# A change to a kernel

A Trainium2 kernel in Tile. Each change is traced through the code before it is run; then its result is given, and at the end why.

## The inputs

From the reference program:

~~~python
D_MODEL = 1024
BATCH = 1
SEQ = 256
DEPTH = 2
N_A_LAYERS = DEPTH // 2
N_B_LAYERS = DEPTH - N_A_LAYERS
DN_ALPHA = (2.0 * DEPTH) ** 0.25
DN_BETA = (8.0 * DEPTH) ** -0.25
LN_EPS = 1e-5
HEAD_NORM_EPS = 1e-6
MIX_WIDTH = D_MODEL
MEM_LEN = 256
MEM_HEADS = 4
MEM_HEAD_DIM = D_MODEL // 16
MEM_WIDTH = MEM_HEADS * MEM_HEAD_DIM
GLA_HEADS = 4
GLA_DV = (MIX_WIDTH - MEM_WIDTH) // GLA_HEADS
GLA_DK = GLA_DV // 2
GLA_GATE_RANK = 16
GLA_TAU = 16.0
GLA_CHUNK = 64
GLA_QK_WIDTH = GLA_HEADS * GLA_DK
GLA_V_WIDTH = GLA_HEADS * GLA_DV
DIL_PAIRS = ((128, 1), (512, 4), (2048, 16))
DIL_GROUPS = len(DIL_PAIRS)
DIL_SLOTS = 6
DIL_HEAD_DIM = (MIX_WIDTH - MEM_WIDTH) // DIL_SLOTS
DIL_BLOCK = 128
DIL_Q_WIDTH = DIL_GROUPS * DIL_SLOTS * DIL_HEAD_DIM
DIL_KV_WIDTH = DIL_SLOTS * DIL_HEAD_DIM
PEER_N_KEYS = 128
PEER_EXPERTS = PEER_N_KEYS * PEER_N_KEYS
PEER_HEADS = 8
PEER_TOPK = 16
PEER_QDIM = 256
PEER_HALF = PEER_QDIM // 2
PEER_TOKEN_BLOCK = 128
A_IN_WIDTH = A_M1
def setup_inputs(seed=0):
    out = dict(first_inputs(seed))
    for name, value in second_inputs(seed + 1).items():
        if name != "x":
            out[name + "_2"] = value
    return out
def setup_inputs(seed=0):
    import zlib
    import numpy as np
    out = dict(_drawn_inputs(seed))
    spreads = {}
    factors = {'a_b_gate': 6.52,
     'a_norm_g': 4.709,
     'nsa_cmp_pos_k_2': 24.504,
     'nsa_cmp_pos_v_2': 24.417,
     'nsa_cmp_w1_k_2': 3.265,
     'nsa_cmp_w2_k_2': 3.28,
     'moe_b_grp_2': 25.906,
     'moe_b_rt_2': 20.159}
    for name, (base, spread) in spreads.items():
        noise = np.random.default_rng([zlib.crc32(name.encode()), seed]).standard_normal(out[name].shape)
        drawn = base * np.exp(spread * noise) if base else spread * noise
        out[name] = jnp.asarray(drawn.astype(out[name].dtype))
    for name, factor in factors.items():
        out[name] = (out[name] * factor).astype(out[name].dtype)
    return out
~~~

## The kernel

This version passes the check below. Parts that the changes do not touch are left out, as marked.

~~~python
import math
from contextlib import ExitStack
import numpy as np
import concourse.bass as bass
import concourse.tile as tile
from concourse import mybir
F32 = mybir.dt.float32
F32R = mybir.dt.float32r
BF16 = mybir.dt.bfloat16
I32 = mybir.dt.int32
U32 = mybir.dt.uint32
AF = mybir.ActivationFunctionType
ALU = mybir.AluOpType
AX = mybir.AxisListType
D = 1024
S = 256
ALPHA = math.sqrt(2.0)
LN_EPS = 1e-5
HEAD_EPS = 1e-6
NEG = -1.0e30
RAW_N = 2048
PIECE_N = 1024
def panels(widths):
    out = []
    for c, w in enumerate(widths):
        kk = min(8, PIECE_N // w)
        k = 0
        while k < 8:
            n = min(kk, 8 - k)
            out.append((c, k, n, w))
            k += n
    return out
def load_units(sizes):
    out, cur, tot = [], [], 0
    for i, n in enumerate(sizes):
        if tot + n > RAW_N:
            out.append(cur)
            cur, tot = [], 0
        cur.append(i)
        tot += n
    out.append(cur)
    return out
# ... lines 43 to 55 left out
GLA_W = {"q": [96] * 4, "k": [96] * 4, "v": [512, 256], "r": [512, 256], "m": [128] * 2}
B_Q = [128] * 18
B_M = [128] * 2
KV_K = [128] * 6
KV_V = [512, 256]
PQ_W = [128] * 16
AB_W = [512, 512, 280, 512, 512, 512]
SB_QK = [128] * 16
SB_V = [512, 512]
RT_W = [20]
# ... lines 66 to 110 left out
CONST_OFF, CONST = const_table()
CONST_EARLY = CONST_OFF["sel"][0]
# ... lines 113 to 175 left out
class Net:
    def __init__(self, nc, tc, a, out, ctx):
# ... lines 178 to 180 left out
        self.const = e(tc.tile_pool(name="const", bufs=1))
        self.state = e(tc.tile_pool(name="state", bufs=1))
        self.sraw = e(tc.tile_pool(name="sraw", bufs=3))
        self.shl = e(tc.tile_pool(name="shl", bufs=4))
        self.w4 = e(tc.tile_pool(name="w4", bufs=4))
        self.sm = e(tc.tile_pool(name="sm", bufs=4))
        self.ps_mm = e(tc.tile_pool(name="ps_mm", bufs=4, space=bass.MemoryType.PSUM))
        self.ps_acc = e(tc.tile_pool(name="ps_acc", bufs=4, space=bass.MemoryType.PSUM))
        self.dram = e(tc.tile_pool(name="dram", bufs=1, space=bass.MemoryType.DRAM))
    def t(self, pool, shape, dt, tag, **k):
        self.n += 1
        return pool.tile(shape, dt, name=f"{tag}_{self.n}", tag=tag, **k)
    def mm(self):
        return self.t(self.ps_mm, [128, 512], F32, "mm")
    def acc(self):
        return self.t(self.ps_acc, [128, 512], F32, "acc")
    def small(self, n, tag, dt=F32, shape=None):
        return self.t(self.sm, shape or [128, n], dt, tag)
    def constants(self):
        nc = self.nc
        n = CONST_EARLY
        c = self.t(self.const, [128, n], F32, "c")
        nc.sync.dma_start(c, self.a["c"][:, 0:n])
        def col(k):
            o, w = CONST_OFF[k]
            return c[:, o : o + w]
        self.ident, self.iota = col("ident"), col("iota")
        self.tri, self.up, self.ntril = col("tri"), col("up"), col("ntril")
        self.identb = self.t(self.const, [128, 128], BF16, "identb")
        nc.vector.tensor_copy(self.identb, self.ident)
        self.causal = self.t(self.const, [128, 128], BF16, "causal")
        nc.vector.tensor_copy(self.causal, col("causal"))
        self.strict = self.t(self.const, [128, 128], BF16, "strict")
        nc.vector.tensor_copy(self.strict, col("strict"))
        self.trim = self.t(self.const, [128, 128], I32, "trim")
        nc.vector.tensor_scalar(self.trim, self.tri, 0.0, None, op0=ALU.is_gt)
        self.bias = {}
        for v in (LN_EPS, HEAD_EPS, 1.0):
            b = self.t(self.const, [128, 1], F32, "bias%d" % len(self.bias))
            nc.vector.memset(b, v)
            self.bias[v] = b
    def load_const(self, pool, key, dt=F32):
        o, w = CONST_OFF[key]
        r = self.t(pool, [128, w], F32, "cl_" + key)
        self.nc.sync.dma_start(r, self.a["c"][:, o : o + w])
        if dt == F32:
            return r
        b = self.t(pool, [128, w], dt, "clb_" + key)
        self.nc.vector.tensor_copy(b, r)
        return b
    def split_to(self, hi, lo, src):
        self.nc.scalar.copy(hi, src)
        self.nc.vector.tensor_tensor(lo, src, hi.bitcast(F32), op=ALU.subtract)
    def split(self, src, n):
        hi = self.t(self.shl, [128, PIECE_N], F32R, "hi")
        lo = self.t(self.shl, [128, PIECE_N], F32R, "lo")
        self.split_to(hi[:, :n], lo[:, :n], src)
        return hi, lo
    def raw(self):
        return self.t(self.sraw, [128, RAW_N], F32, "raw")
    def packed(self, name, widths):
        ps = panels(widths)
        off = 0
        for u in load_units([n * w for _, _, n, w in ps]):
            tot = sum(ps[i][2] * ps[i][3] for i in u)
            raw = self.raw()
            self.nc.sync.dma_start(
                raw[:, :tot], self.a[name][off : off + 128 * tot].rearrange("(p n) -> p n", p=128)
            )
            off += 128 * tot
            o = 0
            for i in u:
                c, k0, n, w = ps[i]
                hi, lo = self.split(raw[:, o : o + n * w], n * w)
                o += n * w
                for k in range(n):
                    yield c, k0 + k, hi[:, k * w : (k + 1) * w], lo[:, k * w : (k + 1) * w]
    def three(self, ps, l, r, start, stop, **k):
        mm = self.nc.tensor.matmul
        mm(ps, l[0], r[0], start=start, stop=False, **k)
        mm(ps, l[0], r[1], start=False, stop=False, **k)
        mm(ps, l[1], r[0], start=False, stop=stop, **k)
    def proj_tw(self, xT, name, widths, sink, first=False, between=None):
        late = []
        for c, k, hi, lo in self.packed(name, widths):
            if k == 0:
                ps = [self.mm(), self.mm()]
            w = widths[c]
            for t in range(2):
                args = (ps[t][:, :w], [z[:, k, t * 128 : (t + 1) * 128] for z in xT], (hi, lo), k == 0, k == 7)
                if t and first and c == 0:
                    late.append(args)
                else:
                    self.three(*args)
            if between and not late:
                between()
            if k == 7:
                while late:
                    self.three(*late.pop(0))
                sink(c, ps)
    def proj_wt(self, xT, name, widths, sink):
        for c, k, hi, lo in self.packed(name, widths):
            if k == 0:
                ps = self.mm()
            w = widths[c]
            self.three(ps[:w, :S], (hi, lo), [z[:, k, :] for z in xT], k == 0, k == 7)
            if k == 7:
                sink(c, ps)
    def hl(self, pool, n, tag):
        return [self.t(pool, [128, n, S], F32R, f"{tag}_{i}") for i in "hl"]
# ... lines 291 to 303 left out
    def residual_ln(self, x, y, idx, after):
        nc = self.nc
        gb = []
        for j in range(2):
            p = self.t(self.w4, [128, D], F32, "w4")
            nc.scalar.dma_start(p, self.a["ln"][idx[0] + j, idx[1] : idx[1] + 1, :].to_broadcast([128, D]))
            gb.append(p)
        for t in range(2):
            pre = self.t(self.w4, [128, D], F32, "w4")
            st = self.small(12, "st", shape=[128, 2, 6])
            for h in range(2):
                sl = slice(h * 512, (h + 1) * 512)
                nc.vector.scalar_tensor_tensor(
                    pre[:, sl], x[:, t, sl], ALPHA, y[t][h], op0=ALU.mult, op1=ALU.add
                )
                nc.vector.bn_stats(st[:, h], pre[:, sl])
            mv = self.small(2, "mv")
            nc.vector.bn_aggr(mv, st)
            sd = self.small(1, "sd")
            nc.scalar.activation(sd, mv[:, 1:2], AF.Sqrt, bias=self.bias[LN_EPS])
            nc.vector.scalar_tensor_tensor(pre, pre, mv[:, 0:1], gb[0], op0=ALU.subtract, op1=ALU.mult)
            rs = self.small(1, "rs")
            nc.vector.reciprocal(rs, sd)
            nc.vector.scalar_tensor_tensor(x[:, t, :], pre, rs, gb[1], op0=ALU.mult, op1=ALU.add)
            after(t)
    def rows(self, ap, r0):
        raw = self.raw()
        self.nc.sync.dma_start(
            raw.rearrange("p (j d) -> p j d", j=2), ap[r0 : r0 + 256].rearrange("(j p) d -> p j d", p=128)
        )
        for j in range(2):
            yield self.split(raw[:, j * D : (j + 1) * D], D)
    def row_mm(self, out, lt, w, first, last):
        for h in range(2):
            self.three(out[h], lt, [z[:, h * 512 : (h + 1) * 512] for z in w], first, last)
    def out_ln(self, x, cT, name, idx, pairs, after, between=None):
        bank = self.mm if between else self.acc
        y = [[bank(), bank()] for _ in range(2)]
        lhs = lambda k, t: [z[:, k, t * 128 : (t + 1) * 128] for z in cT]
        late = []
        for i, p in enumerate(pairs):
            for j, w in enumerate(self.rows(self.a[name], p * 256)):
                k, n = 2 * p + j, 2 * i + j
                self.row_mm(y[0], lhs(k, 0), w, n == 0, n == 7)
                late.append((k, n, w))
                if n < 4:
                    self.row_mm(y[1], lhs(k, 1), w, n == 0, n == 7)
                    late.pop()
                    if between:
                        between()
        for k, n, w in late:
            self.row_mm(y[1], lhs(k, 1), w, n == 0, n == 7)
        self.residual_ln(x, y, idx, after)
    def mem_kv(self, pool, l):
        km = self.t(pool, [128, 2, S], F32, "km")
        vm = self.t(pool, [128, 2, 256], F32, "vm")
        with self.tc.tile_pool(name=f"memT{l}", bufs=1) as p:
            mT = self.hl(p, 8, "memT")
            self.load_T("memT", mT)
            self.proj_wt(mT, f"mem_k{l}", [128, 128], lambda c, ps: self.nc.scalar.copy(km[:, c, :], ps[:, :S]))
            def sv(c, ps):
                for t in range(2):
                    self.nc.scalar.copy(vm[:, t, :], ps[t][:, :256])
            self.proj_tw(mT, f"mem_v{l}", [256], sv)
        return km, vm
    def load_T(self, name, hl, split=True):
        res = []
        for k in range(0, 8, 4):
            raw = self.raw()
            r = raw[:, : 4 * S].rearrange("p (k t) -> p k t", k=4)
            self.nc.sync.dma_start(r, self.a[name][:, k : k + 4, :])
            res.append(r)
            if split:
                self.split_to(hl[0][:, k : k + 4], hl[1][:, k : k + 4], r)
        return res
    def mem_attn(self, pool, l, qmT, cT):
        nc = self.nc
        kmT, vm = self.kv
        sc = 64 ** -0.5
        Ps = {}
        for half in range(2):
            r = slice(half * 64, half * 64 + 64)
            for t in range(2):
                tt = slice(t * 128, t * 128 + 128)
                ps = self.mm()
                for p in range(2):
                    nc.tensor.matmul(ps[:, p * S : (p + 1) * S], qmT[r, p, tt], kmT[r, p, :], start=True, stop=True)
                p3 = ps.rearrange("q (p m) -> q p m", p=2)
                mx = self.small(2, "mmx")
                nc.vector.tensor_reduce(mx, p3, axis=AX.X, op=ALU.max)
                nm = self.small(2, "mnm")
                nc.vector.tensor_scalar(nm, mx, -sc, None, op0=ALU.mult)
                P = self.t(self.w4, [128, 2, S], F32, "w4")
# ... lines 397 to 405 left out
                Ps[half, t] = P
        yield
        for half in range(2):
            r = slice(half * 64, half * 64 + 64)
            PT = self.t(pool, [128, 2, 2, S], F32, "memPT", bufs=1)
            for t in range(2):
                P = Ps[half, t]
# ... lines 413 to 429 left out
    def gla(self, xT, cT, ctx):
        nc = self.nc
        hg = self.hg
        pool = ctx.enter_context(self.tc.tile_pool(name="gla", bufs=1))
# ... lines 434 to 474 left out
        def sq(c, ps):
            nc.vector.scalar_tensor_tensor(qt[:, c], ps[:96, :S], sc, ebT[:, c], op0=ALU.mult, op1=ALU.mult)
        def sk(c, ps):
            nc.scalar.copy(kr[:, c], ps[:96, :S])
            nc.vector.tensor_tensor(kt[:, c], ps[:96, :S], nbT[:, c], op=ALU.mult)
# ... lines 480 to 482 left out
        def sgv(c, ps):
            for t in range(2):
                nc.scalar.copy(v[:, t, c * 512 : c * 512 + GLA_W["v"][c]], ps[t][:, : GLA_W["v"][c]])
# ... lines 486 to 492 left out
        for t in range(2):
# ... lines 494 to 497 left out
            A = pl([128, 4, 128], f"at{t}")
# ... lines 499 to 561 left out
        ma = self.mem_attn(pool, 0, qmT, cT)
        next(ma)
        def sr(c, ps):
            if c == 0:
                next(ma, None)
            w = GLA_W["r"][c]
            for t in range(2):
                r = pl([128, 512], "r", bufs=2)
                nc.scalar.activation(r[:, :w], ps[t][:, :w], AF.Silu)
                sl = slice(c * 512, c * 512 + w)
                nc.vector.tensor_tensor(mix[:, t, sl], mix[:, t, sl], r[:, :w], op=ALU.mult)
                self.to_T(mix, cT, k0=4 * c, n=w // 128, ts=(t,), src0=4 * c)
        self.proj_tw(xT, "gla_r", GLA_W["r"], sr)
    def dilated(self, xT, cT, ctx):
        nc = self.nc
        pool = ctx.enter_context(self.tc.tile_pool(name="dil", bufs=1))
# ... lines 578 to 584 left out
        def sv(c, ps):
            for t in range(2):
                nc.scalar.copy(v[:, t, c * 512 : c * 512 + KV_V[c]], ps[t][:, : KV_V[c]])
# ... lines 588 to 590 left out
        ma = self.mem_attn(pool, 1, qmT, cT)
        next(ma)
        sc = 128 ** -0.5
        def attend(s):
            res = []
            for t in range(2):
# ... lines 597 to 620 left out
                P = self.t(self.w4, [128, 3, 256], F32, "w4")
# ... lines 622 to 639 left out
        def combine(s, Pn):
            PT = pl([128, 3, 128], "PT", bufs=2)
# ... lines 642 to 654 left out
        def sq(c, ps):
            s, g = divmod(c, 3)
            nc.scalar.copy(qT[:, g * 6 + s], ps[:, :S])
            if c == 1:
                next(ma, None)
            if g == 2:
                pend.append((s, attend(s)))
                if len(pend) > 1:
                    combine(*pend.pop(0))
        self.proj_wt(xT, "b_q", B_Q, sq)
        combine(*pend.pop(0))
    def peer(self, l, x, xT, idx, ctx, after, R=10, SP=14):
        nc = self.nc
        pool = ctx.enter_context(self.tc.tile_pool(name=f"peer{l}", bufs=1))
# ... lines 669 to 675 left out
        def top16(src, n, best, where):
            nc.vector.max(best[:, 0:8], src)
            nc.vector.max_index(where[:, 0:8], best[:, 0:8], src)
            rep = self.small(128, "rep", shape=[128, 128])[:, :n]
            nc.vector.match_replace(rep, best[:, 0:8], src, -3.0e38)
            nc.vector.max(best[:, 8:16], rep)
            nc.vector.max_index(where[:, 8:16], best[:, 8:16], rep)
        def sq(hp, ps):
            q = pl([128, S], "q", bufs=3)
            nc.scalar.copy(q, ps[:, :S])
            s = self.acc()
            for t in range(2):
                nc.tensor.matmul(
                    s[:, t * 128 : (t + 1) * 128], q[:, t * 128 : (t + 1) * 128], sk[:, hp % 2, :], start=True, stop=True
                )
            for t in range(2):
                top16(s[:, t * 128 : (t + 1) * 128], 128, top[:, t, hp], tix[:, t, hp])
        gh = {}
        def first_H():
# ... lines 695 to 708 left out
            return g
        def hidden_w(c, between=lambda: None):
            for kh in range(2):
                raw = self.raw()
                nc.sync.dma_start(raw, self.a[f"peer_u{l}"][c, kh].rearrange("p k e -> p (k e)"))
                for i in range(2):
                    w = self.split(raw[:, i * 1024 : (i + 1) * 1024], 1024)
                    for k2 in range(2):
                        yield kh * 4 + i * 2 + k2, [z[:, k2 * 512 : (k2 + 1) * 512] for z in w]
                    between()
        def keep(c, src, f):
            g = pl([128, 4, S], "gs", bufs=2) if c < SP else pl([128, 4, S], "gh", bufs=R)
            for i in range(2):
                f(g[:, 2 * i : 2 * i + 2], src[i].rearrange("p (b t) -> p b t", b=2))
            if c < SP:
                nc.scalar.dma_start(Hd[c], g.rearrange("p b t -> p (b t)"))
            else:
                gh[c] = g
        def turn(g):
            ps = [self.mm(), self.mm()]
            for b in range(4):
                for t in range(2):
                    o = b % 2 * S + t * 128
                    nc.tensor.transpose(ps[b // 2][:, o : o + 128], g[:, t, b * 128 : (b + 1) * 128], self.ident)
            keep(0, ps, nc.scalar.copy)
        def H(c, between=lambda: None):
            ps = [self.mm(), self.mm()]
            for k, w in hidden_w(c, between):
                for b in range(4):
                    self.three(
                        ps[b // 2][:, b % 2 * S : (b % 2 + 1) * S], [z[:, b * 128 : (b + 1) * 128] for z in w],
                        [z[:, k] for z in xT], k == 0 and b % 2 == 0, k == 7, skip_group_check=True,
                    )
            keep(c, ps, lambda o, i: nc.scalar.activation(o, i, AF.Gelu))
        def back(c):
            gh[c] = pl([128, 4, S], "gh", bufs=R)
            nc.sync.dma_start(gh[c].rearrange("p b t -> p (b t)"), Hd[c])
# ... lines 746 to 749 left out
        def choose():
            for t in range(2):
                yield from pick(t)
            for t in range(2):
                yield from build_G(t)
        def pick(t):
            tv = top[:, t].rearrange("p (h a) i -> p h a i", a=2)
# ... lines 757 to 766 left out
            pos = pl([128, 8, 16], "pos", U32)
            yield 2.0
            for h in range(8):
                top16(cand[:, h], 72, best[:, h], pos[:, h])
                yield 2.0
            pf = pos.rearrange("p h k -> p (h k)")
            sh = pl([128, 3, 128], "sh", U32)
# ... lines 774 to 786 left out
            nc.vector.tensor_tensor(jb, pf, tmp, op=ALU.subtract)
            yield 2.0
            e = pl([128, 8, 16], "e")
            nc.vector.tensor_tensor(e, best, best[:, :, 0:1].to_broadcast([128, 8, 16]), op=ALU.subtract)
# ... lines 791 to 796 left out
            nc.vector.tensor_copy(tixf, tix[:, t])
            yield 2.0
            iab = work[:, :256].rearrange("p (a k) -> p a k", a=2)
            for a in range(2):
                for hh in range(2):
# ... lines 802 to 812 left out
                    nc.vector.tensor_reduce(iab[:, a, hh * 64 : (hh + 1) * 64], oh, axis=AX.X, op=ALU.add)
                    yield 2.0
            tt = slice(t * 128, (t + 1) * 128)
            ps = self.acc()
# ... lines 817 to 820 left out
            for i in (1, 2):
                nc.vector.tensor_scalar(slots[i + 2][:, tt], slots[i][:, tt], -1.0, None, op0=ALU.mult)
            yield 2.0
        iaT, ibT, gT, nibT, ngT = slots
        def build_G(t):
            for t0 in range(t * 128, (t + 1) * 128, 16):
                stage = pl([128, 128, 16], "at", bufs=2)
                for q in range(4):
# ... lines 829 to 848 left out
                    nc.scalar.copy(stage[:, :, 4 * q : 4 * q + 4], ps.rearrange("p (t a) -> p a t", t=4))
                    yield 1.2
                nc.scalar.dma_start(Gd[t0 // 16], stage.rearrange("p a t -> p (a t)"))
        at = {}
        G2 = []
        def prep(c):
            if c % 2 == 0:
                G2.append(pl([128, 16, 128], "G", bufs=2))
                nc.sync.dma_start(G2[-1], Gd[:, :, c * 64 : (c + 2) * 64].rearrange("k p f -> p k f"))
            G = G2[-1][:, :, c % 2 * 64 : (c % 2 + 1) * 64]
            g = gh.pop(c)
            g4 = g.rearrange("p a (k t) -> p a k t", k=16)
            nc.vector.tensor_tensor(g4, g4, G.rearrange("p k (a t) -> p a k t", a=4), op=ALU.mult)
            at[c] = pl([128, 2, 4, S], "at", F32R, bufs=2)
            self.split_to(at[c][:, 0], at[c][:, 1], g)
        out = []
        order = list(range(SP, 32)) + list(range(SP))
        def V(c):
            a = at.pop(c)
            if not out:
                out.extend([self.acc(), self.acc()] for _ in range(2))
            late = []
            for i in range(2):
                for j, w in enumerate(self.rows(self.a[f"peer_v{l}"], c * 512 + i * 256)):
                    b = i * 2 + j
                    for t in range(2):
                        args = (out[t], [a[:, z, b, t * 128 : (t + 1) * 128] for z in range(2)], w,
                                c == order[0] and b == 0, c == order[-1] and b == 3)
                        if t and c == order[-1]:
                            late.append(args)
                        else:
# ... lines 880 to 886 left out
        def drive():
            done[1] += step
            while done[0] < done[1]:
                u = next(gen, None)
                if u is None:
                    break
                done[0] += u
        for c in range(1, n1):
            H(c, drive)
        for _ in gen:
# ... lines 897 to 906 left out
    def scores(self, qT, kT, rows, gate):
        nc = self.nc
        sc = 64 ** -0.5
        res = []
        for t in range(2):
            tt = slice(t * 128, (t + 1) * 128)
            nk = 128 * (t + 1)
            per = 4 // (t + 1)
            P = self.t(self.w4, [128, 4, 256], F32, "w4")
            mx, nm, z, rz = [self.small(4, n) for n in ("cmx", "cnm", "cz", "crz")]
            banks = []
            for b in range(t + 1):
                ps = self.mm()
                p3 = ps.rearrange("q (j k) -> q j k", j=per)
                for i in range(per):
                    j = b * per + i
                    nc.tensor.matmul(p3[:, i], qT(j)[rows, tt], kT(j)[rows, :nk], start=i == 0, stop=False,
                                     skip_group_check=True)
                nc.tensor.matmul(
                    p3[:, :, nk - 128 : nk], self.identb, self.causal[:, None, :].to_broadcast([128, per, 128]),
                    start=False, stop=True, skip_group_check=True,
                )
                nc.vector.tensor_reduce(mx[:, b * per : (b + 1) * per], p3, axis=AX.X, op=ALU.max)
                banks.append(p3)
            nc.vector.tensor_scalar(nm, mx, -sc, None, op0=ALU.mult)
            for j in range(4):
                nc.scalar.activation(
                    P[:, j, :nk], banks[j // per][:, j % per], AF.Exp, bias=nm[:, j : j + 1], scale=sc,
                    accum_out=z[:, j : j + 1],
                )
            nc.vector.reciprocal(rz, z)
            if gate is not None:
                nc.vector.tensor_tensor(rz, rz, gate[t], op=ALU.mult)
            nc.vector.tensor_tensor(
                P[:, :, :nk], P[:, :, :nk], rz[:, :, None].to_broadcast([128, 4, nk]), op=ALU.mult
            )
            res.append(P)
        return res
    def turn(self, Ps, out):
        for t in range(2):
            for k in range(t + 1):
                pt = self.acc()
                for j in range(4):
                    self.nc.tensor.transpose(
                        pt[:, j * 128 : (j + 1) * 128], Ps[t][:, j, k * 128 : (k + 1) * 128], self.ident
                    )
                self.nc.scalar.copy(out[:, :, t + k, :], pt.rearrange("q (j t) -> q j t", j=4))
    def even(self, xT, cT, ctx):
        nc = self.nc
        pool = ctx.enter_context(self.tc.tile_pool(name="even", bufs=1))
# ... lines 957 to 984 left out
            r = pl([128, 2, 32], "r" + n)
            nc.vector.tensor_scalar(kk, ang, 1.0 / tau, quarter, op0=ALU.mult, op1=ALU.add)
            nc.vector.tensor_scalar(kk, kk, big, None, op0=ALU.add)
            nc.vector.tensor_scalar(kk, kk, big, None, op0=ALU.subtract)
            nc.vector.scalar_tensor_tensor(r, kk, -c1, ang, op0=ALU.mult, op1=ALU.add)
            nc.vector.scalar_tensor_tensor(r, kk, -c2, r, op0=ALU.mult, op1=ALU.add)
            nc.vector.scalar_tensor_tensor(r, kk, -c3, r, op0=ALU.mult, op1=ALU.add)
            pi32 = 3.1415925
            nc.vector.tensor_scalar(r, r, quarter * tau, pi32, op0=ALU.add, op1=ALU.min)
            nc.vector.tensor_scalar(r, r, -pi32, None, op0=ALU.max)
            nc.scalar.activation(r, r, AF.Sin)
            trig[n] = r
        nsin = pl([128, 2, 32], "nsin")
        nc.vector.tensor_scalar(nsin, trig["sin"], -1.0, None, op0=ALU.mult)
        def rope(ps, t, nh):
            n = nh * 64
            o = pl([128, 512], "rope", bufs=2)
            u = pl([128, 512], "ropeu", bufs=2)
            p4 = ps[:, :n].rearrange("p (h a d) -> p h a d", a=2, d=32)
            u4 = u[:, :n].rearrange("p (h a d) -> p h a d", a=2, d=32)
            nc.vector.tensor_tensor(
                o[:, :n].rearrange("p (h d) -> p h d", d=32), ps[:, :n].rearrange("p (h d) -> p h d", d=32),
                trig["cos"][:, t : t + 1, :].to_broadcast([128, 2 * nh, 32]), op=ALU.mult,
            )
            for a, sn in ((0, nsin), (1, trig["sin"])):
                nc.vector.tensor_tensor(
                    u4[:, :, a], p4[:, :, 1 - a], sn[:, t : t + 1, :].to_broadcast([128, nh, 32]), op=ALU.mult
                )
            nc.vector.tensor_tensor(o[:, :n], o[:, :n], u[:, :n], op=ALU.add)
            return o
        qaT, qmT, kmT = [pl([128, 4, S], n) for n in ("qaT", "qmT", "kmT")]
        kswT = pl([128, 2, S], "kswT")
        kvc = pl([128, 2, 2, 128], "kvc")
        vs = pl([128, 2, 2, 128], "vs")
        vm = pl([128, 2, 512], "vm")
        gate = pl([128, 2, 24], "gate")
        def to_pairs(o, dst, t, n, off=0):
            ps = self.acc()
            for j in range(n):
                nc.tensor.transpose(ps[:, j * 128 : (j + 1) * 128], o[:, off + j * 128 : off + (j + 1) * 128], self.ident)
            nc.scalar.copy(dst[:, :n, t * 128 : (t + 1) * 128], ps[:, : n * 128].rearrange("p (j t) -> p j t", j=n))
        jobs = []
        def go():
            while jobs:
                try:
                    return next(jobs[0])
                except StopIteration:
                    jobs.pop(0)
        def sink(c, ps):
            for t in range(2):
                if c in (1, 3, 4):
                    to_pairs(rope(ps[t], t, 8), {1: qaT, 3: qmT, 4: kmT}[c], t, 4)
                elif c == 0:
                    o = rope(ps[t], t, 6)
                    nc.vector.tensor_copy(kvc[:, 0, t], o[:, 0:128])
                    to_pairs(o, kswT, t, 2, off=128)
                    nc.scalar.copy(kvc[:, 1, t], ps[t][:, 384:512])
                elif c == 2:
                    nc.scalar.copy(vs[:, 0, t], ps[t][:, 0:128])
                    nc.scalar.copy(vs[:, 1, t], ps[t][:, 128:256])
                    nc.scalar.activation(gate[:, t], ps[t][:, 256:280], AF.Sigmoid)
                else:
                    nc.scalar.copy(vm[:, t], ps[t])
            if c in work:
                jobs.append(work[c]())
        kcT = pl([128, 15], "kcT")
        vc = pl([15, 128], "vc")
        def compress():
            kps, hs = [], []
            for i in range(2):
                ps = self.acc()
                for h in range(2):
                    for t in range(2):
                        for par in range(2):
                            nc.tensor.matmul(
                                ps[par * 64 : par * 64 + 64, h * 128 + t * 64 : h * 128 + t * 64 + 64],
                                kvc[:, i, t, h * 64 : (h + 1) * 64], sel[:, par * 64 : par * 64 + 64],
                                start=True, stop=True,
                            )
                kp = pl([128, 2, 128], "kp", bufs=2)
                nc.vector.tensor_copy(kp, ps[:, :256].rearrange("p (h u) -> p h u", h=2))
                kps.append(kp)
                yield
            for i, n in enumerate("kv"):
                k4 = kps[i].rearrange("p h (n s) -> p s h n", s=8)
                kx = pl([128, 2, 8, 2, 15], "kx", bufs=2)
                for g in range(2):
                    nc.vector.tensor_tensor(
                        kx[:, g], k4[:, :, :, g : g + 15],
                        cpos[:, i * 16 + g * 8 : i * 16 + g * 8 + 8][:, :, None, None].to_broadcast([128, 8, 2, 15]),
                        op=ALU.add,
                    )
                kf = kx.rearrange("p g s h n -> p (g s) (h n)")
                p1 = self.acc()
                for c in range(16):
                    nc.tensor.matmul(p1[:, :30], w1[n][:, c], kf[:, c], start=c == 0, stop=c == 15)
                h1 = pl([128, 30], "h1", bufs=2)
                nc.scalar.activation(h1, p1[:, :30], AF.Gelu_apprx_tanh)
                hs.append(h1)
                yield
            for i, n in enumerate("kv"):
                p3 = self.acc()
                for h in range(2):
                    hh = hs[i][:, h * 15 : (h + 1) * 15]
                    if n == "k":
                        nc.tensor.matmul(p3[h * 64 : h * 64 + 64, 0:15], w2[:, 0:64], hh, start=True, stop=True)
                    else:
                        nc.tensor.matmul(p3[0:15, h * 64 : (h + 1) * 64], hh, w2[:, 64:128], start=True, stop=True)
                if n == "k":
                    nc.vector.tensor_copy(kcT, p3[:, 0:15])
                else:
                    nc.vector.tensor_copy(vc, p3[0:15, 0:128])
            yield
        mm = lambda o, l, r, st, sp: nc.tensor.matmul(o, l, r, start=st, stop=sp, skip_group_check=True)
        def moba():
            Ps = []
            for h in range(2):
                Ps.append(
                    self.scores(lambda j: qmT[:, j], lambda j: kmT[:, j], slice(h * 64, h * 64 + 64), None)
                )
                for _ in range(4):
                    yield
            oms = []
            for half in range(2):
                om = pl([128, 4, 3, 128], "PT", bufs=3)
                self.turn(Ps[half], om)
                oms.append(om)
                yield
            for half in range(2):
                rows = slice(half * 64, half * 64 + 64)
                for pp in range(2):
                    ps = self.acc()
                    for i in range(2):
                        j = 2 * pp + i
                        a, b = i * S, i * S + 128
                        hs = slice((2 * j + half) * 64, (2 * j + half) * 64 + 64)
                        mm(ps[rows, a : a + S], vm[:, 0, hs], oms[half][:, j, 0:2, :], True, False)
                        mm(ps[rows, b : b + 128], vm[:, 1, hs], oms[half][:, j, 2, :], False, True)
                    k0 = 4 + 2 * pp
                    self.split_to(
                        cT[0][rows, k0 : k0 + 2, :], cT[1][rows, k0 : k0 + 2, :],
                        ps[rows].rearrange("q (j t) -> q j t", j=2),
                    )
                yield
        g4 = gate.rearrange("p t (h b) -> p t h b", b=3)
        sc = 64 ** -0.5
        def compressed(half):
            rows = slice(half * 64, half * 64 + 64)
            PC = pl([15, 4, S], "PC", bufs=2)
            es = []
            for t in range(2):
                tt = slice(t * 128, (t + 1) * 128)
                ps = self.acc()
                p3 = ps[:, :60].rearrange("q (j n) -> q j n", j=4)
                for j in range(4):
                    nc.tensor.matmul(p3[:, j], qaT[rows, j, tt], kcT[rows, :], start=j == 0, stop=False,
                                     skip_group_check=True)
                nc.tensor.matmul(
                    p3, self.identb, cadd[:, None, t * 15 : (t + 1) * 15].to_broadcast([128, 4, 15]),
                    start=False, stop=True, skip_group_check=True,
                )
                mx = self.small(4, "xmx")
                nc.vector.tensor_reduce(mx, p3, axis=AX.X, op=ALU.max)
                e = pl([128, 4, 15], "ce", bufs=4)
                nc.vector.tensor_tensor(e, p3, mx[:, :, None].to_broadcast([128, 4, 15]), op=ALU.subtract)
                nc.scalar.activation(e, e, AF.Exp, scale=sc)
                nc.vector.tensor_tensor(
                    e, e, cone[:, None, t * 15 : (t + 1) * 15].to_broadcast([128, 4, 15]), op=ALU.mult
                )
                z = self.small(4, "xz")
                nc.vector.tensor_reduce(z, e, axis=AX.X, op=ALU.add)
                nc.vector.tensor_scalar(z, z, 1e-30, None, op0=ALU.max)
                nc.vector.reciprocal(z, z)
                nc.vector.tensor_tensor(z, z, g4[:, t, half * 4 : half * 4 + 4, 0], op=ALU.mult)
                nc.vector.tensor_tensor(e, e, z[:, :, None].to_broadcast([128, 4, 15]), op=ALU.mult)
                es.append(e)
            def turn():
                for t, e in enumerate(es):
                    pt = self.acc()
                    for j in range(4):
                        nc.tensor.transpose(pt[0:15, j * 128 : (j + 1) * 128], e[:, j], self.ident)
                    nc.scalar.copy(
                        PC[:, :, t * 128 : (t + 1) * 128], pt[0:15, :].rearrange("q (j t) -> q j t", j=4)
                    )
                return PC
            return turn
        def unit(half, b):
            return self.scores(
                lambda j: qaT[:, j], lambda j: kswT[:, b], slice(half * 64, half * 64 + 64),
                [g4[:, t, half * 4 : half * 4 + 4, 1 + b] for t in range(2)],
            )
        def turned(Ps):
            o = pl([128, 4, 3, 128], "PT", bufs=3)
            self.turn(Ps, o)
            return o
        def nsa():
            order = [(h, b) for h in range(2) for b in range(2)]
            ahead = {order[0]: unit(*order[0])}
            yield
            for n, (half, b) in enumerate(order):
                if b == 0:
                    pc = compressed(half)
                    PT = []
                    yield
                if n + 1 < 4:
                    ahead[order[n + 1]] = unit(*order[n + 1])
                    yield
                PT.append(turned(ahead.pop((half, b))))
                yield
                if b == 0:
                    PC = pc()
                    yield
                    continue
                rows = slice(half * 64, half * 64 + 64)
                for pp in range(2):
                    ps = self.acc()
                    for i in range(2):
                        j = 2 * pp + i
                        a, c = i * S, i * S + 128
                        mm(ps[rows, a : a + S], vc[:, rows], PC[:, j], True, False)
                        for x in range(2):
                            mm(ps[rows, a : a + S], vs[:, x, 0, rows], PT[x][:, j, 0:2, :], False, False)
                            mm(ps[rows, c : c + 128], vs[:, x, 1, rows], PT[x][:, j, 2, :], False, x == 1)
                    self.split_to(
                        cT[0][rows, 2 * pp : 2 * pp + 2, :], cT[1][rows, 2 * pp : 2 * pp + 2, :],
                        ps[rows].rearrange("q (j t) -> q j t", j=2),
                    )
                    yield
        work = {0: compress, 2: nsa, 4: moba}
        self.proj_tw(xT, "ab_in", AB_W, sink, first=True, between=go)
        return go
    def stick(self, xT, cT, ctx):
        nc = self.nc
        pool = ctx.enter_context(self.tc.tile_pool(name="stick", bufs=1))
        pl = lambda shape, tag, dt=F32, **k: self.t(pool, shape, dt, tag, **k)
        none = pl([128, 128], "none")
        nc.vector.memset(none, -1.0)
        qT, kT = pl([128, 8, S], "qT"), pl([128, 8, S], "kT")
        v = pl([128, 2, D], "v")
        gens = []
        def go():
            if gens and next(gens[0], True):
                gens.pop(0)
        def sqk(c, ps):
            p = c // 2
            if c % 2 == 0:
                nc.scalar.mul(qT[:, p], ps[:, :S], 0.125)
            else:
                nc.scalar.copy(kT[:, p], ps[:, :S])
            go()
            if c % 4 == 3:
                gens.append(batch(p - 1))
                go()
        def sv(c, ps):
            for t in range(2):
                nc.scalar.copy(v[:, t, c * 512 : (c + 1) * 512], ps[t])
        mm = lambda o, l, r, st, sp: nc.tensor.matmul(o, l, r, start=st, stop=sp, skip_group_check=True)
        heads = [(p, half) for p in range(2) for half in range(2)]
        def batch(p0):
            zs = []
            n = S + 128
            L = pl([128, 4, n], "L", bufs=2)
            for i, (dp, half) in enumerate(heads):
                rows = slice(half * 64, half * 64 + 64)
                z = self.acc()
                p = p0 + dp
                B = z[:, S:n]
                mm(z[:, :S], kT[rows, p, 0:128], qT[rows, p, :], True, False)
                mm(B, kT[rows, p, 128:256], qT[rows, p, 128:256], False, False)
                mm(z[:, 0:128], self.identb, self.strict, False, False)
                mm(B, self.identb, self.strict, False, True)
                nc.scalar.activation(L[:, i], z[:, :n], AF.Abs)
                zs.append(z)
            nc.scalar.activation(L, L, AF.Exp, scale=-1.0)
            nc.scalar.activation(L, L, AF.Ln, bias=self.bias[1.0])
            for i, z in enumerate(zs):
                nc.vector.scalar_tensor_tensor(L[:, i], z[:, :n], 0.0, L[:, i], op0=ALU.max, op1=ALU.add)
            yield
            yield
            yield
            for i, z in enumerate(zs):
                mm(z[:, :S], self.ntril, L[:, i, :S], False, False)
                mm(z[:, 128:256], none, L[:, i, S:], False, False)
                mm(z[:, S:n], self.ntril, L[:, i, S:], False, True)
                nc.scalar.activation(L[:, i], z[:, :n], AF.Exp)
            yield
            o = self.mm() if p0 < 6 else self.acc()
            for i, (dp, half) in enumerate(heads):
                rows = slice(half * 64, half * 64 + 64)
                p, c0 = p0 + dp, dp * S
                hs = slice((2 * p + half) * 64, (2 * p + half) * 64 + 64)
                mm(o[rows, c0 : c0 + S], v[:, 0, hs], L[:, i, :S], True, False)
                mm(o[rows, c0 + 128 : c0 + 256], v[:, 1, hs], L[:, i, S:], False, True)
            self.split_to(
                cT[0][:, p0 : p0 + 2, :], cT[1][:, p0 : p0 + 2, :], o.rearrange("p (j t) -> p j t", j=2)
            )
            yield True
        self.proj_tw(xT, "sb_v", SB_V, sv, first=True)
        self.proj_wt(xT, "sb_qk", SB_QK, sqk)
        return go
    def first_max(self, pool, src, desc, n):
        TT, RD = self.nc.vector.tensor_tensor, self.nc.vector.tensor_reduce
        B4 = [128, 2, 4]
        m, r = [self.t(pool, [128, 2], F32, k + n) for k in "mr"]
        oh = self.t(pool, B4, F32, "oh" + n)
        d4 = desc[:, None, :].to_broadcast(B4)
        RD(m, src, axis=AX.X, op=ALU.max)
        TT(oh, src, m[:, :, None].to_broadcast(B4), op=ALU.is_equal)
        TT(oh, oh, d4, op=ALU.mult)
        RD(r, oh, axis=AX.X, op=ALU.max)
        TT(oh, d4, r[:, :, None].to_broadcast(B4), op=ALU.is_equal)
        return m, oh
    def route(self, pool, l, xT):
        nc = self.nc
        pl = lambda shape, tag, dt=F32, **k: self.t(pool, shape, dt, tag, **k)
        rb = pl([128, 20], "rb")
        nc.scalar.dma_start(rb, self.a[f"rt_b{l}"].to_broadcast([128, 20]))
        lg = pl([128, 2, 20], "lg")
        def sink(c, ps):
            for t in range(2):
                nc.vector.tensor_tensor(lg[:, t], ps[t][:, :20], rb, op=ALU.add)
        self.proj_tw(xT, f"rt_w{l}", RT_W, sink, first=True)
        TT, TS, RD = nc.vector.tensor_tensor, nc.vector.tensor_scalar, nc.vector.tensor_reduce
        B4 = [128, 2, 4]
        bc = lambda ap: ap[:, :, None].to_broadcast(B4)
        desc = pl([128, 4], "desc")
        TS(desc, self.iota[:, 0:4], -1.0, 4.0, op0=ALU.mult, op1=ALU.add)
        gl = lg[:, :, 0:4]
        gm, og = self.first_max(pool, gl, desc, "g")
        def combine():
            eg, zg = pl(B4, "eg"), pl([128, 2], "zg")
            TT(eg, gl, bc(gm), op=ALU.subtract)
            nc.scalar.activation(eg, eg, AF.Exp)
            RD(zg, eg, axis=AX.X, op=ALU.add)
            nc.vector.reciprocal(zg, zg)
            sel, tmp = pl(B4, "sel"), pl(B4, "stmp")
            for g in range(4):
                dst = sel if g == 0 else tmp
# ... lines 1323 to 1347 left out
    def moe(self, l, x, xT, idx, ctx, after):
        nc = self.nc
        pool = ctx.enter_context(self.tc.tile_pool(name=f"moe{l}", bufs=1))
        pl = lambda shape, tag, dt=F32, **k: self.t(pool, shape, dt, tag, **k)
        TT, TS, RD = nc.vector.tensor_tensor, nc.vector.tensor_scalar, nc.vector.tensor_reduce
        STT = nc.vector.scalar_tensor_tensor
        NW = 640
# ... lines 1355 to 1382 left out
        def gather(c0, n, dst):
            xs = [self.split(x[:, t, :], D) for t in range(2)]
            for k in range(8):
                ps = self.mm()
                for i, (t, z) in enumerate((t, z) for t in range(2) for z in range(2)):
                    mm(ps[:, :n], xs[t][z][:, k * 128 : (k + 1) * 128], perm[:, t, c0 : c0 + n],
                       start=i == 0, stop=i == 3)
                self.split_to(dst[0][:, k], dst[1][:, k], ps[:, :n])
# ... lines 1391 to 1393 left out
        def weights(w, dst):
            ps = self.mm()
            for t in range(2):
                mm(ps[:, :16], permf[:, t, w * 128 : (w + 1) * 128], comb[0][:, t], start=t == 0, stop=t == 1)
            nc.vector.tensor_copy(dst, ps[:, :16])
        permT = pl([128, 5, S], "permT", F32R)
        def prepare():
            comb.append(combine())
            for w in range(4):
                weights(w, cg[:, w])
            for w in range(5):
                ps = self.mm()
                for t in range(2):
                    nc.tensor.transpose(
                        ps[:, t * 128 : (t + 1) * 128], permf[:, t, w * 128 : (w + 1) * 128], self.ident
                    )
                nc.scalar.copy(permT[:, w], ps[:, :S])
# ... lines 1411 to 1432 left out
        def down(e, hl, out, first, last):
            for f, w in enumerate(self.rows(self.a[f"moe_d{l}"][e], 0)):
                self.row_mm(out, [z[:, f] for z in hl], w, first and f == 0, last and f == 1)
        def serve(w, lhs, c, experts):
            out = [self.acc(), self.acc()]
            hl = up(experts[0], lhs, c)
            for i, e in enumerate(experts):
                nx = up(experts[i + 1], lhs, c) if i + 1 < len(experts) else None
                down(e, hl, out, i == 0, nx is None)
                hl = nx
            for h in range(2):
                sl = slice(h * 512, (h + 1) * 512)
                self.split_to(yh[0][:, w, sl], yh[1][:, w, sl], out[h])
# ... lines 1446 to 1469 left out
    def new_xT(self):
        return self.hl(self.state, 8, "xT")
    def run(self, stages=None, x0=None):
# ... lines 1473 to 1475 left out
        load_x = lambda: nc.sync.dma_start(
            x, (self.a["x"] if x0 is None else x0).rearrange("(t p) d -> p t d", p=128)
        )
        if todo[0] != "mix0":
# ... lines 1480 to 1494 left out
        for i, st in enumerate(todo):
            n = int(st[-1])
            nxt = []
            def after(t):
                if i + 1 == len(todo):
                    nc.sync.dma_start(self.out[t * 128 : (t + 1) * 128, :], x[:, t, :])
                    return
                if not nxt:
                    nxt.append(self.new_xT())
                self.to_T(x, nxt[0], ts=(t,))
            with ExitStack() as ctx:
                if st[:3] == "mix":
                    cpool = ctx.enter_context(self.tc.tile_pool(name=f"cat{n}", bufs=1))
# ... lines 1508 to 1510 left out
                    def out_ln(rest=None):
                        if n == 0:
                            load_x()
                        self.out_ln(
                            x, cT, ("w_out0", "w_out1", "ab_out", "sb_out")[n], (0 if n < 2 else 4, n % 2),
                            ([3, 0, 1, 2], [3, 0, 1, 2], [0, 1, 2, 3], [0, 1, 2, 3])[n], after, rest,
                        )
# ... lines 1518 to 1529 left out
def kernel(**inputs):
# ... lines 1531 to 1534 left out
    aps = {
        k: nc.dram_tensor(f"in_{k}", v.shape, mybir.dt.from_np(v.dtype), kind="ExternalInput").ap()
        for k, v in arrays.items()
    }
    out = nc.dram_tensor("out_0_dram", (S, D), F32, kind="ExternalOutput").ap()
# ... lines 1540 to 1544 left out
~~~

## The check

Each version is built for the chip and then run in the instruction-level simulator with its race detector on. The run must end, and the outputs must be finite and agree with the reference within bounds. A version can fail by a data race, a semaphore race, a deadlock, NaN or inf, wrong values, a read of memory that it has not written, or a refusal by the build. The simulator fills memory that was never written with NaN and refuses most reads of bytes that still belong to an earlier tile. Tile gives a tile its slot at its first write; tiles of one tag take their slots in the order in which the code first writes them, while other ready work may be reordered; a deadlock over slots is found when the kernel is built.

## Change 1, to the kernel above

~~~diff
--- before.py
+++ after.py
@@ -1051,6 +1051,8 @@
         vc = pl([15, 128], "vc")
         def compress():
             kps, hs = [], []
+            yield
+            yield
             for i in range(2):
                 ps = self.acc()
                 for h in range(2):
@@ -1065,6 +1067,7 @@
                 nc.vector.tensor_copy(kp, ps[:, :256].rearrange("p (h u) -> p h u", h=2))
                 kps.append(kp)
                 yield
+            yield
             for i, n in enumerate("kv"):
                 k4 = kps[i].rearrange("p h (n s) -> p s h n", s=8)
                 kx = pl([128, 2, 8, 2, 15], "kx", bufs=2)
@@ -1082,6 +1085,7 @@
                 nc.scalar.activation(h1, p1[:, :30], AF.Gelu_apprx_tanh)
                 hs.append(h1)
                 yield
+            yield
             for i, n in enumerate("kv"):
                 p3 = self.acc()
                 for h in range(2):
@@ -1098,6 +1102,7 @@
         mm = lambda o, l, r, st, sp: nc.tensor.matmul(o, l, r, start=st, stop=sp, skip_group_check=True)
         def moba():
             Ps = []
+            yield
             for h in range(2):
                 Ps.append(
                     self.scores(lambda j: qmT[:, j], lambda j: kmT[:, j], slice(h * 64, h * 64 + 64), None)
@@ -1179,6 +1184,7 @@
             return o
         def nsa():
             order = [(h, b) for h in range(2) for b in range(2)]
+            yield
             ahead = {order[0]: unit(*order[0])}
             yield
             for n, (half, b) in enumerate(order):
~~~

### Trace

1. Hunks in order.
 - `compress`, start: two bare `yield`s before the `ps = self.acc()` loop.
 - `compress`, after the `kps` loop: one bare `yield`.
 - `compress`, after the `h1` loop: one bare `yield`.
 - `moba`: one bare `yield` after `Ps = []`.
 - `nsa`: one bare `yield` before the first `unit`.
 No tile, tag, bank or index expression is altered. What moves is which call of `go` runs which piece, and where each piece lands in the instruction order.

2. How many calls of `go` exist? `go` does one `next(jobs[0])`, and on StopIteration pops and tries the next job in the same call. `proj_tw` calls `between` once per (c, k) yielded by `packed`. Widths 512 and 280 both give eight k values (panels of 2 or 3). At c = 0, `first=True` fills `late` before the test `if between and not late`, so there are no calls. Columns 1 to 5 give 8 calls each, 40 in all. `out_ln` calls `between` only under `if n < 4`: four more, and `pairs` is [0, 1, 2, 3] for this layer, so n = k.

3. `compress`, queued by `sink(0)`. Its yields were 2 + 2 + 1 = 5 and are now 2 + 2 + 1 + 2 + 1 + 1 = 9. Calls 1 to 8 fall in column 1; call 9, in column 2, is the last yield; the next call pops it. Does `nsa` then meet an unwritten `kcT` or `vc`? `nsa` is queued only by `sink(2)`, after that column's eight calls, so both tensors are written first. These four yields only spend calls that were idle.

4. `nsa`, from column 3. Old yields: 1 after the first `unit`, then for n = 0, 1, 2, 3 the counts 4, 4, 4, 3, giving 16: exactly columns 3 and 4. Now there are 17. Column 3 takes 1 to 8, column 4 takes 9 to 16, and the 17th (the last `pp` of half 1) runs at the first call of column 5. It still writes `cT` blocks 0 to 3 before `out_ln` starts, so the nsa output is whole.

5. `moba`, queued by `sink(4)`. Old yields: 4 + 4 after the two `scores`, 2 after `self.turn`, 2 after the two output halves: 12. Formerly column 5 gave 8 and `out_ln` gave 4, which is exact. Now there are 13:
 - next 1: nothing
 - next 2: scores half 0
 - next 6: scores half 1
 - next 10, 11: the two turns
 - next 12, 13: the halves that run `self.split_to(cT[0][rows, k0 : k0 + 2, :], ...)` with `k0 = 4 + 2 * pp`

 Column 5's first call went to `nsa`, so 7 remain. With the four of `out_ln`, that makes 11 nexts. Next 12 and next 13 are not reached.

6. What reads those bytes? `out_ln` at n = 4 runs `self.row_mm(y[0], lhs(k, 0), w, ...)` with k = 4, and `lhs` slices `z[:, k, ...]` of `cT`. Blocks 4 to 7 on both row halves have no writer other than `moba` in the printed code. By n = 4 `between` is no longer called.

7. Could something drain the jobs? Part of `run` is left out (1508-1510 and 1518-1529). The printed wrapper passes `rest` straight to `self.out_ln`. A drain after it would come too late, because the matmul reads are already traced. `stick` is consistent with no drain: its last batch has taken one of five steps by the end of `proj_wt`, and the four `between` calls finish it exactly. No printed line closes the question for `moba`.

8. Slots: does the shift create a deadlock first? `y` takes all four `mm` banks. The second `scores` of `moba` (next 6) falls on call 7 of column 5, before `y`; the pieces run in `out_ln` are idle steps and turns, which use `acc`. The four `P` tiles in `w4` are read by the turns at next 10 and 11, so `residual_ln` can have their slots. No cycle appears.

9. Forecast: the two late yields, one in `nsa` and one in `moba`, exhaust a budget that was exact, so the projection reads `cT` blocks 4 to 7 that nobody wrote. Those bytes are untouched or an earlier pool's, so the read itself should be flagged first. This holds on every schedule.

Verdict before the run: it reads memory that it has not written, or goes out of bounds (chance of passing: 4 in 100).

### Result

The version read memory that it had not written, or went out of bounds.

~~~text
RuntimeError: Attempt to read data for sbuf tensor cT_h_2790_19204 (id: 2300) accessed memory that's potentially conflicting with
  - tix_1685_11153 (line 192, 
~~~

## Trying a fix

Steps 4 to 6 found it: one yield too many in `nsa` and one in `moba` leave moba's last two pieces unrun. The message matches: `cT_h_2790_19204` is read over bytes of `tix_1685_11153`, an earlier tile's. Both budgets must return to 16 and 12 yields before `out_ln` reads.

~~~diff
--- before.py
+++ after.py
@@ -1108,5 +1108,5 @@
                     self.scores(lambda j: qmT[:, j], lambda j: kmT[:, j], slice(h * 64, h * 64 + 64), None)
                 )
-                for _ in range(4):
+                for _ in range(4 - h):
                     yield
             oms = []
@@ -1187,5 +1187,4 @@
             yield
             ahead = {order[0]: unit(*order[0])}
-            yield
             for n, (half, b) in enumerate(order):
                 if b == 0:
~~~

All added yields stay. `nsa` counts 1 + 4 + 4 + 4 + 3 = 16, filling columns 3 and 4. `moba` counts 1 + 4 + 3 + 2 + 2 = 12: eight calls in column 5 and four in `out_ln`, with the turns at 9 and 10 and the `cT` halves at 11 and 12. The risk is slots: the first `unit` and `compressed` now share a call, but use `mm` and `acc` separately, and `w4` still holds at most four live `P` tiles. That weighs little. Chance of passing: 93 in 100.

The patched version passed the check.

The run confirms the patch: both results are complete before `out_ln` reads them; it was not run on a chip. It cures the fault and keeps all six added yields. It gives up the boundary between the first `unit` and `compressed`, and one idle call before the turns. "Both budgets must return to 16 and 12" is too strict: 17 and 11 also fit 28. `out_ln` could instead drain before n = 4.

## Why change 1 failed

The rule comes from the code: a generator's writes exist only if enough calls of `go` reach them before the first read. Before the change the protection was the count itself: 28 calls for 28 yields, with no drain behind them. That the reader is the matmul in `row_mm` is likely, since the message names no instruction.

By the code a chip would be harmed too (not run): MoBA's output is not computed before the read, and the projection would multiply leftover bytes.

The trace in hindsight. The forecast was right, by the true cause. Steps 4 and 5 decided it, and both hold when recounted. Step 3's count for `compress` also holds, its four added yields being absorbed by idle calls of columns 1 and 2, and so does step 7's account of `stick`.

Step 7 touched left-out lines of `run`; the result settles that nothing there drained the jobs before the read. Step 9's doubt between untouched bytes and an earlier pool's is settled by `tix`: an earlier tile's bytes. The patched version, back at 16 and 12 with every added yield kept, passed.

To carry over. When a change adds a `yield` to a generator that is stepped a fixed number of times, count the steps on offer against the steps needed up to the first read of its result. Here four added yields were free and the other two, on a budget with no slack, lost the last writes.
